# A change to a kernel

A Trainium2 kernel in Tile. Each change is traced through the code before it is run; then its result is given, and at the end why.

## The inputs

From the reference program:

~~~python
D_MODEL = 1024
BATCH = 1
SEQ = 1024
DEPTH = 2
HEAD_DIM = 64
ROPE_THETA = 10000.0
EPS = 1e-6
N_MIXERS = 2
DIL_GROUPS = ((128, 1), (512, 4), (2048, 16))
N_DIL_GROUPS = len(DIL_GROUPS)
DIL_HEADS = D_MODEL // HEAD_DIM
DIL_WIDTH = DIL_HEADS * HEAD_DIM
DIL_IN = 3 * N_DIL_GROUPS * DIL_WIDTH + DIL_WIDTH
DIFF_HEADS = D_MODEL // HEAD_DIM // 2
DIFF_QK_DIM = HEAD_DIM
DIFF_V_DIM = 2 * HEAD_DIM
DIFF_WIDTH = DIFF_HEADS * DIFF_V_DIM
DIFF_QK_WIDTH = 2 * DIFF_HEADS * DIFF_QK_DIM
DIFF_IN = 2 * DIFF_QK_WIDTH + 2 * DIFF_WIDTH
Q_BLOCK = 128
N_DIL_LAYERS = (DEPTH + 1) // 2
N_DIFF_LAYERS = DEPTH // 2
kernel_name = "hybrid_dilated_diff_attention_trunk"
_drawn_inputs = setup_inputs
def setup_inputs(seed: int = 0) -> dict:
    key = jax.random.key(seed)
    ks = jax.random.split(key, 12)
    f32 = jnp.float32
    x = jax.random.normal(ks[0], (BATCH, SEQ, D_MODEL), f32)
    norm_pre = 1.0 + 0.05 * jax.random.normal(ks[1], (DEPTH, D_MODEL), f32)
    norm_post = 1.0 + 0.05 * jax.random.normal(ks[2], (DEPTH, D_MODEL), f32)
    dil_w_in = jax.random.normal(ks[3], (N_DIL_LAYERS, D_MODEL, DIL_IN), f32) * D_MODEL ** -0.5
    dil_w_out = jax.random.normal(ks[4], (N_DIL_LAYERS, DIL_WIDTH, D_MODEL), f32) * DIL_WIDTH ** -0.5
    diff_w_in = jax.random.normal(ks[5], (N_DIFF_LAYERS, D_MODEL, DIFF_IN), f32) * D_MODEL ** -0.5
    diff_w_out = jax.random.normal(ks[6], (N_DIFF_LAYERS, DIFF_WIDTH, D_MODEL), f32) * DIFF_WIDTH ** -0.5
    diff_lambda_q1 = 0.1 * jax.random.normal(ks[7], (N_DIFF_LAYERS, DIFF_QK_DIM), f32)
    diff_lambda_k1 = 0.1 * jax.random.normal(ks[8], (N_DIFF_LAYERS, DIFF_QK_DIM), f32)
    diff_lambda_q2 = 0.1 * jax.random.normal(ks[9], (N_DIFF_LAYERS, DIFF_QK_DIM), f32)
    diff_lambda_k2 = 0.1 * jax.random.normal(ks[10], (N_DIFF_LAYERS, DIFF_QK_DIM), f32)
    diff_subln = 1.0 + 0.05 * jax.random.normal(ks[11], (N_DIFF_LAYERS, DIFF_V_DIM), f32)
    return {"x": x, "norm_pre": norm_pre, "norm_post": norm_post,
            "dil_w_in": dil_w_in, "dil_w_out": dil_w_out,
            "diff_w_in": diff_w_in, "diff_w_out": diff_w_out,
            "diff_lambda_q1": diff_lambda_q1, "diff_lambda_k1": diff_lambda_k1,
            "diff_lambda_q2": diff_lambda_q2, "diff_lambda_k2": diff_lambda_k2,
            "diff_subln": diff_subln}
def setup_inputs(seed=0):
    import zlib
    import numpy as np
    out = dict(_drawn_inputs(seed))
    spreads = {}
    factors = {'diff_lambda_q2': 23.962,
     'diff_lambda_k2': 46.168,
     'diff_lambda_q1': 8.0,
     'diff_lambda_k1': 8.0}
    for name, (base, spread) in spreads.items():
        noise = np.random.default_rng([zlib.crc32(name.encode()), seed]).standard_normal(out[name].shape)
        drawn = base * np.exp(spread * noise) if base else spread * noise
        out[name] = __import__('jax').numpy.asarray(drawn.astype(out[name].dtype))
    for name, factor in factors.items():
        out[name] = (out[name] * factor).astype(out[name].dtype)
    return out
~~~

## The kernel

This version passes the check below.

~~~python
import math
from contextlib import ExitStack
import numpy as np
import concourse.bass as bass
import concourse.tile as tile
from concourse import mybir
from concourse._compat import with_exitstack
F32 = mybir.dt.float32
F32R = mybir.dt.float32r
AF = mybir.ActivationFunctionType
ALU = mybir.AluOpType
AX = mybir.AxisListType
PSUM = bass.MemoryType.PSUM
DRAM = bass.MemoryType.DRAM
P = 128
T = 1024
D = 1024
KT = D // P
NB = T // P
HD = 64
NG = 3
EPS = 1e-6
NEG = -1.0e30
QSCALE = HD ** -0.5
LAMBDA_INIT = 0.8 - 0.6 * math.exp(-0.3 * 1)
SQ_SHIFT = 2.0 ** -32
SQ_CLAMP = 2.0 ** 72
SQ_LIMIT = 2.0 ** 64
LEAD0, RATE0, LATE0 = 1.9, 2.2, 2
LEAD1, RATE1, LATE1 = 2.2, 1.05, 2
def tables():
    tok = np.arange(T)
    expo = -np.arange(0, HD, 2, dtype=np.float32) / np.float32(HD)
    freqs = np.power(np.float32(10000.0), expo).astype(np.float32)
    ang = (tok.astype(np.float32)[None, :] * freqs[:, None]).astype(np.float32)
    cos, sin = np.cos(ang).astype(np.float32), np.sin(ang).astype(np.float32)
    sc = np.float32(QSCALE)
    cos = np.stack([cos * sc, cos * sc, cos, cos], axis=1).reshape(128, T)
    sin = np.stack([sin * sc, sin * sc, sin, sin], axis=1).reshape(128, T)
    def add(ok):
        return np.where(ok, 0.0, NEG).astype(np.float32)
    p = np.arange(128)
    prev = add(p[None, :] >= p[:, None])
    cur = add(p[None, :] <= p[:, None])
    pair = add((p[None, :] <= p[:, None]) & ((p[None, :] - p[:, None]) % 2 == 0))
    zero = np.zeros((128, 512), np.float32)
    return {
        "cos": np.ascontiguousarray(cos),
        "sin": np.ascontiguousarray(sin),
        "masks": np.ascontiguousarray(np.concatenate([prev, cur, pair], axis=1)),
        "maskd": np.ascontiguousarray(np.concatenate([zero, cur], axis=1)),
        "ident": np.eye(128, dtype=np.float32),
    }
@with_exitstack
def trunk(ctx: ExitStack, tc: tile.TileContext, a: dict, out: bass.AP):
    nc = tc.nc
    ctx.enter_context(tc.manual_schedule(engines={mybir.EngineType.PE}))
    x_v = a["x"][0].rearrange("(n p) c -> n p c", p=P)
    out_v = out[0].rearrange("(n p) c -> n p c", p=P)
    dram = ctx.enter_context(tc.tile_pool(name="dram", bufs=1, space=DRAM))
    v0_d = dram.tile([NG, 16, NB, P, P], F32, name="v0_d")
    v1_d = dram.tile([8, NB, P, 2 * P], F32, name="v1_d")
    st_d = dram.tile([16, NG, 2, T], F32, name="st_d")
    wt_d = dram.tile([16, NG, T], F32, name="wt_d")
    y_d = [dram.tile([KT, P, T], F32, name=f"y_d{l}") for l in range(2)]
    sil_d = [dram.tile([KT, P, T], F32, name=f"sil_d{l}") for l in range(2)]
    qk_d = dram.tile([32, 4, 2, 32, T], F32, name="qk_d")
    h1_d = dram.tile([NB, P, D], F32, name="h1_d")
    keep = ctx.enter_context(tc.tile_pool(name="keep", bufs=1))
    wp = ctx.enter_context(tc.tile_pool(name="wp", bufs=3))
    ps = ctx.enter_context(tc.tile_pool(name="ps", bufs=2, space=PSUM))
    XH = keep.tile([P, KT, T], F32R, name="XH")
    XL = keep.tile([P, KT, T], F32R, name="XL")
    ident = keep.tile([P, P], F32, name="ident")
    nc.sync.dma_start(ident, a["ident"])
    half_neg = keep.tile([P, 4], F32, name="half_neg")
    nc.vector.memset(half_neg, -0.5)
    def low(eng, o, full, hi):
        eng.tensor_tensor(o, full, hi.bitcast(F32), ALU.subtract)
    turn = [0]
    def alt():
        turn[0] += 1
        return nc.vector if turn[0] % 2 else nc.gpsimd
    def rstd(pool, ss, scale, tag):
        v = pool.tile([P, 1], F32, tag=tag + "v", name="v")
        r = pool.tile([P, 1], F32, tag=tag + "r", name="r")
        nc.vector.tensor_scalar(v, ss, scale, EPS, ALU.mult, ALU.add)
        nc.gpsimd.tensor_tensor(r, v, half_neg[:, 0:1], ALU.pow)
        return r
    def normed(pool, rows, g_b):
        ss = pool.tile([P, 1], F32, tag="ss", name="ss")
        xn = pool.tile([P, D], F32, tag="xn", name="xn")
        nc.scalar.activation(xn, rows, AF.Square, accum_out=ss)
        r = rstd(pool, ss, 1.0 / D, "pre")
        nc.vector.scalar_tensor_tensor(xn, rows, r, g_b, ALU.mult, ALU.mult)
        return xn
    def to_xt(xn, n, tag):
        for c in range(2):
            pt = ps.tile([P, 512], F32, tag=tag, name="pt_x")
            for j in range(4):
                kt = 4 * c + j
                nc.tensor.transpose(
                    out=pt[:, ts(j)], in_=xn[:, ts(kt)], identity=ident
                )
            src = pt.rearrange("p (j q) -> p j q", j=4)
            hi = XH[:, 4 * c : 4 * c + 4, ts(n)]
            nc.scalar.copy(hi, src)
            low(nc.vector, XL[:, 4 * c : 4 * c + 4, ts(n)], src, hi)
    def exp_table():
        tc.keep_in_program_order(nc.scalar.preload_act_table_set("exp_and_others"))
    def ts(j, w=P):
        return slice(j * w, (j + 1) * w)
    def bcast_row(pool, src, tag):
        t = pool.tile([P, D], F32, tag=tag, name=tag, bufs=1)
        nc.sync.dma_start(t, src.partition_broadcast(P))
        return t
    def raw_tile(shape):
        return wp.tile(shape, F32, tag="raw", name="raw", bufs=2)
    def w_tiles(shape):
        return (
            wp.tile(shape, F32R, tag="wh", name="wh"),
            wp.tile(shape, F32R, tag="wl", name="wl"),
        )
    def split(wh, wl, raw, eng=None):
        nc.scalar.copy(wh, raw)
        low(eng or alt(), wl, raw, wh)
    def w_cols(w, c0, nc_):
        return w[:, c0 : c0 + nc_].rearrange("(k p) c -> p k c", p=P)
    def load_cols(w, c0):
        raw = raw_tile([P, KT, P])
        nc.sync.dma_start(raw, w_cols(w, c0, P))
        return raw
    def v_unit(w, c0, xh_, xl_, dst):
        parts = []
        for c in range(2):
            raw = raw_tile([P, 4, 256])
            nc.sync.dma_start(
                raw, w[4 * c * P : 4 * (c + 1) * P, c0 : c0 + 256].rearrange("(k p) c -> p k c", p=P)
            )
            wh, wl = w_tiles([P, 4, 256])
            split(wh, wl, raw, nc.vector)
            parts.append((wh, wl))
        for b2 in range(NB // 2):
            pv = ps.tile([P, 512], F32, tag="pj", name="pv")
            k = 0
            for c in range(2):
                for e in range(2):
                    o = pv[:, ts(e, 256)]
                    for j in range(4):
                        wh, wl = (t[:, j, :] for t in parts[c])
                        xh, xl = (t[:, 4 * c + j, ts(2 * b2 + e)] for t in (xh_, xl_))
                        for l, r_ in ((xh, wh), (xh, wl), (xl, wh)):
                            nc.tensor.matmul(o, lhsT=l, rhs=r_, start=k == 0, stop=k == 6 * KT - 1,
                                             skip_group_check=True)
                            k += 1
                            yield 256
            dst(b2, pv)
    written = set()
    def qk_unit(pool, unit, w, cq, ck, sub=1, on_pool=False):
        raws = [load_cols(w, cq), load_cols(w, ck)]
        tiles = []
        for half in range(2):
            wh, wl = w_tiles([P, KT, P])
            for s, raw in enumerate(raws):
                src = raw.rearrange("p k (h e f) -> p k h e f", h=2, e=2)[:, :, :, half, :]
                dh = wh.rearrange("p k (f s h) -> p k s h f", s=2, h=2)[:, :, s]
                dl = wl.rearrange("p k (f s h) -> p k s h f", s=2, h=2)[:, :, s]
                split(dh, dl, src)
            tiles.append((wh, wl))
        r = pool.tile([P, 2, T], F32, tag="r", name="r", bufs=1)
        for c in range(2):
            tok = ts(c, 512)
            pp = []
            for half in range(2):
                o = ps.tile([P, 512], F32, tag="pj", name="pqk")
                yield from project(o, *tiles[half], tok)
                pp.append(o)
            nat = (lambda t: t) if sub == 1 else (lambda t: t.rearrange("p (a r) -> p a r", r=sub))
            put = lambda t: t.rearrange("p (r c a) -> p c a r", r=sub, c=2)[:, c]
            if sub == 1:
                put = lambda t: t[:, tok]
            x, eng = pp, nc.vector
            if on_pool:
                x, eng = [pool.tile([P, 512], F32, tag="x", name="x") for _ in range(2)], nc.gpsimd
                for i in range(2):
                    nc.scalar.copy(x[i], pp[i])
            t1, t2, t3, t4 = (
                pool.tile([P, 512], F32, tag="t", name="t", bufs=3 - on_pool) if i < 2 or not on_pool
                else x[i - 2] for i in range(4))
            eng.tensor_mul(t1, x[0], cos[:, tok])
            eng.tensor_mul(t3, x[0], sin[:, tok])
            eng.tensor_mul(t2, x[1], sin[:, tok])
            nc.gpsimd.tensor_sub(put(r[:, 0, :]), nat(t1), nat(t2))
            eng.tensor_mul(t4, x[1], cos[:, tok])
            nc.gpsimd.tensor_add(put(r[:, 1, :]), nat(t4), nat(t3))
        written.add(unit)
        for e in range(2):
            nc.sync.dma_start(qk_d[unit, :, e].rearrange("s f t -> f s t"), r[:, e, :])
    def heads_in(pool, unit, h):
        stack = []
        for s in range(2):
            t = pool.tile([P, T], F32, tag="qs", name="qs")
            src = qk_d[unit, 2 * s + h].rearrange("e f t -> (e f) t")
            for i in range(2):
                nc.sync.dma_start(t[64 * i : 64 * i + 64], src)
            stack.append(t)
        qs, ks = stack
        qh, ql, ka = (pool.tile([P, T], F32R, tag=t, name=t) for t in ("qh", "ql", "ka"))
        nc.scalar.copy(qh, qs)
        nc.scalar.copy(ka, ks)
        low(nc.gpsimd, ql, qs, qh)
        low(nc.vector, ka[64:], ks[64:], ka[64:])
        return qh, ql, ka
    def project(o, wh, wl, tok):
        k = 0
        for kt in range(KT):
            for l, r_ in ((wh, XH), (wh, XL), (wl, XH)):
                nc.tensor.matmul(o, lhsT=l[:, kt, :], rhs=r_[:, kt, tok], start=k == 0, stop=k == 3 * KT - 1)
                k += 1
                yield 512
    def gate_unit(pool, layer, w, c0, f, among_exp=False):
        raw = load_cols(w, c0)
        wh, wl = w_tiles([P, KT, P])
        split(wh, wl, raw)
        for c in range(2):
            o = ps.tile([P, 512], F32, tag="pj", name="pg")
            yield from project(o, wh, wl, ts(c, 512))
            s = pool.tile([P, 512], F32, tag="sil", name="sil", bufs=1 if among_exp else 3)
            if among_exp:
                nc.scalar.activation(s, o, AF.Exp, scale=-1.0)
                nc.vector.tensor_scalar_add(s, s, 1.0)
                for j in range(2):
                    nc.vector.reciprocal(s[:, ts(j, 256)], s[:, ts(j, 256)])
                nc.vector.tensor_mul(s, s, o)
            else:
                nc.scalar.activation(s, o, AF.Silu)
            nc.sync.dma_start(sil_d[layer][f, :, ts(c, 512)], s)
        written.add(("gate", layer, f))
    def run(gen):
        for _ in gen:
            pass
    class Filler:
        def __init__(self, gen):
            self.gen, self.credit = gen, 0.0
        def __call__(self, cycles):
            self.credit += cycles
            while self.gen is not None and self.credit > 0:
                try:
                    cost = next(self.gen)
                except StopIteration:
                    self.gen = None
                    return
                if cost is None:
                    self.credit = 0.0
                    return
                self.credit -= cost
        def until(self, unit):
            while unit not in written:
                self.credit -= next(self.gen)
        def rest(self):
            if self.gen is not None:
                run(self.gen)
                self.gen = None
    stored = set()
    def put_y(layer, kt, c, y):
        tok = ts(c, 512)
        if kt == KT - 1:
            nc.scalar.copy(XH[:, kt, tok], y)
            low(nc.vector, XL[:, kt, tok], y, XH[:, kt, tok])
        else:
            nc.sync.dma_start(y_d[layer][kt, :, tok], y)
            if c:
                stored.add((layer, kt))
    def out_block(n, banks, kt, wh, wl):
        for k, (l, r_) in enumerate(((XH, wh), (XH, wl), (XL, wh))):
            for c in range(2):
                nc.tensor.matmul(
                    banks[c], lhsT=l[:, kt, ts(n)], rhs=r_[:, ts(c, 512)],
                    start=kt == 0 and k == 0, stop=kt == KT - 1 and k == 2,
                )
                yield 512
    def out_banks(n):
        return [ps.tile([P, 512], F32, tag=("pj", "s", "pt")[n % 3], name="po") for _ in range(2)]
    def out_weights(pool, w, kt):
        raw = raw_tile([P, D])
        nc.sync.dma_start(raw, w[ts(kt), :])
        if pool is None:
            wh, wl = w_tiles([P, D])
        else:
            wh, wl = (pool.tile([P, D], F32R, tag=f"{t}{kt}", name=t, bufs=1) for t in ("owh", "owl"))
        split(wh, wl, raw)
        return wh, wl
    def out_first(layer, w, banks):
        banks += out_banks(0)
        for kt in range(KT - 1):
            while (layer, kt) not in stored:
                yield None
            yr = raw_tile([P, T])
            nc.sync.dma_start(yr, y_d[layer][kt])
            split(XH[:, kt, :], XL[:, kt, :], yr)
            yield from out_block(0, banks, kt, *out_weights(None, w, kt))
    RESIDENT = 6
    def out_rest(pool, w, banks, finish):
        later, ws = [], {}
        for blocks in ((1, 2), (3, 4), (5, 6), (7,)):
            bs = {n: out_banks(n) for n in blocks}
            for kt in range(KT):
                if kt < RESIDENT and kt not in ws:
                    ws[kt] = out_weights(pool, w, kt)
                wt = ws[kt] if kt in ws else out_weights(None, w, kt)
                if blocks[0] == 1 and kt == KT - 1:
                    run(out_block(0, banks, kt, *wt))
                    later.append(finish(0, *banks))
                for n in blocks:
                    run(out_block(n, bs[n], kt, *wt))
            ready, later = later, []
            for n in blocks:
                later.append(finish(n, *bs[n]))
            if blocks == (7,):
                return ready + later
            for f in ready:
                if f is not None:
                    f()
    def post_norm(pool, p0, p1, g_b, res):
        s2 = pool.tile([P, 2], F32, tag="s2", name="s2")
        ss = pool.tile([P, 1], F32, tag="pss", name="pss")
        t = pool.tile([P, D], F32, tag="pn", name="pn")
        for c, p_ in enumerate((p0, p1)):
            nc.scalar.activation(t[:, ts(c, 512)], p_, AF.Square, accum_out=s2[:, c : c + 1])
        nc.vector.tensor_add(ss, s2[:, 0:1], s2[:, 1:2])
        r = rstd(pool, ss, 1.0 / D, "post")
        for c, p_ in enumerate((p0, p1)):
            nc.vector.scalar_tensor_tensor(
                t[:, ts(c, 512)], p_, r, g_b[:, ts(c, 512)], ALU.mult, ALU.mult
            )
        nc.gpsimd.tensor_add(t, t, res)
        return t
    w0 = a["dil_w_in"][0]
    SUB = (1, 4, 8)
    def by_residue(t, sub):
        return t.rearrange("p (a r) -> p r a", r=sub)
    with tc.tile_pool(name="v0", bufs=3) as vp:
        XBH = vp.tile([P, KT, T], F32R, name="XBH", bufs=1)
        XBL = vp.tile([P, KT, T], F32R, name="XBL", bufs=1)
        def values0(g, quads):
            xh_, xl_ = (XH, XL) if g == 0 else (XBH, XBL)
            for qd in quads:
                def dst(b2, pv, qd=qd):
                    vs = vp.tile([P, 2, 4, 2, HD], F32R, tag="v", name="vs")
                    src = pv.rearrange("p (b h f) -> p (b h) f", b=2, h=4)
                    hi = vs.rearrange("p b h e f -> p (b h) e f")
                    nc.scalar.copy(hi[:, :, 0, :], src)
                    low(nc.vector, hi[:, :, 1, :], src, hi[:, :, 0, :])
                    for e in range(2):
                        nc.sync.dma_start(
                            v0_d[g, 4 * qd : 4 * qd + 4, 2 * b2 + e].rearrange("h k c -> k h c"),
                            vs[:, e].rearrange("p h e f -> p h (e f)").bitcast(F32),
                        )
                yield from v_unit(w0, 2 * NG * D + g * D + qd * 256, xh_, xl_, dst)
        def reorder(sub):
            for kt in range(KT):
                for i, (d_, s_) in enumerate(((XBH, XH), (XBL, XL))):
                    o = d_[:, kt, :].rearrange("p (r a) -> p r a", r=sub)
                    v = by_residue(s_[:, kt, :], sub).bitcast(F32)
                    if i == 0:
                        nc.scalar.copy(o, v)
                    else:
                        alt().tensor_copy(o, v)
        with tc.tile_pool(name="start", bufs=2) as sp:
            g_b = bcast_row(sp, a["norm_pre"][0], "g_b")
            v = values0(0, (0,))
            for n in range(NB):
                xb = sp.tile([P, D], F32, tag="xb", name="xb")
                nc.sync.dma_start(xb, x_v[n])
                to_xt(normed(sp, xb, g_b), n, "pt")
                if n >= 2 and n % 2 == 0:
                    for _ in range(48):
                        next(v)
            run(v)
        run(values0(0, (1,)))
        reorder(SUB[1])
        for f in range(4):
            run(gate_unit(vp, 0, w0, 3 * NG * D + f * P, f))
        run(values0(1, range(4)))
        reorder(SUB[2])
        for f in range(4, 8 - LATE0):
            run(gate_unit(vp, 0, w0, 3 * NG * D + f * P, f))
        run(values0(0, (2, 3)))
        run(values0(2, range(4)))
    cos = keep.tile([P, T], F32, name="cos")
    sin = keep.tile([P, T], F32, name="sin")
    nc.sync.dma_start(cos, a["cos"])
    nc.sync.dma_start(sin, a["sin"])
    exp_table()
    with tc.tile_pool(name="l0", bufs=2) as lp:
        masks = lp.tile([P, 384], F32, tag="masks", name="masks", bufs=1)
        nc.sync.dma_start(masks, a["masks"])
        mask = [masks[:, 0:256], masks[:, 0:256], masks[:, 256:384]]
        class Head:
            def __init__(self, pr, g, h):
                self.pr, self.g, self.h = pr, g, h
                self.pb, self.pt, self.parts = {}, {}, {}
            def load(self):
                self.fin = heads_in(lp, NG * self.pr + self.g, self.h)
                self.vt = lp.tile([P, NB, P], F32R, tag="v", name="vt")
                nc.sync.dma_start(
                    self.vt.bitcast(F32), v0_d[self.g, 2 * self.pr + self.h].rearrange("b k c -> k b c"))
            def column(self, b):
                return 4 * (b % 2) + b // 2 if self.g == 1 else b
            def keys(self, b):
                alone = self.g == 2 or (b == 0 if self.g == 0 else b % 2 == 0)
                return (b, 1) if alone else (b - 1, 2)
            def scores(self, c):
                qh, ql, ka = self.fin
                st = self.st
                sc = ps.tile([P, 512], F32, tag="s", name="sc")
                pm = lp.tile([P, 512], F32, tag="pm", name="pm", bufs=4)
                nm = lp.tile([P, 2], F32, tag="nm", name="nm")
                cost = 0
                jobs = []
                for b in (2 * c, 2 * c + 1):
                    k0, nk = self.keys(b)
                    w_ = nk * P
                    cols = slice(256 * (b % 2), 256 * (b % 2) + w_)
                    kv = ka[:, k0 * P : k0 * P + w_]
                    for k, q in enumerate((qh, ql)):
                        nc.tensor.matmul(sc[:, cols], lhsT=q[:, ts(b)], rhs=kv, start=k == 0, stop=k == 1)
                        cost += 256
                    for i in range(nk):
                        self.pb[b, k0 + i] = pm[:, cols.start + i * P : cols.start + (i + 1) * P]
                    jobs.append((b % 2, cols, w_, self.column(b)))
                for e, cols, w_, j in jobs:
                    m = mask[self.g]
                    nc.vector.tensor_tensor_reduce(
                        pm[:, cols], sc[:, cols], m[:, m.shape[1] - w_ :], 1.0, -3.0e38,
                        ALU.add, ALU.max, st[:, 0, j : j + 1])
                    nc.vector.tensor_scalar_mul(nm[:, e : e + 1], st[:, 0, j : j + 1], -1.0)
                    nc.scalar.activation(
                        pm[:, cols], pm[:, cols], AF.Exp, bias=nm[:, e : e + 1],
                        accum_out=st[:, 1, j : j + 1])
                return cost
            def transposes(self, c):
                tp = ps.tile([P, 512], F32, tag="pt", name="tp")
                n = 0
                for kb in (2 * c, 2 * c + 1):
                    for b in (kb, kb + 1):
                        if (b, kb) in self.pb:
                            self.pt[kb, b] = n
                            nc.tensor.transpose(out=tp[:, ts(n)], in_=self.pb.pop((b, kb)), identity=ident)
                            n += 1
                w_ = n * P
                ph = lp.tile([P, 512], F32R, tag="ph", name="ph")
                pl = lp.tile([P, 512], F32R, tag="pl", name="pl")
                nc.scalar.copy(ph[:, :w_], tp[:, :w_])
                low(nc.vector, pl[:, :w_], tp[:, :w_], ph[:, :w_])
                self.parts[c] = (ph, pl)
                return 256 * n
            def product(self, c):
                cost = 0
                if c == 0:
                    self.up = [None, None]
                for kb in (2 * c, 2 * c + 1):
                    for half in range(2):
                        qs = [b for b in range(4 * half, 4 * half + 4) if (kb, b) in self.pt]
                        if not qs:
                            continue
                        first = self.up[half] is None
                        if first:
                            self.up[half] = ps.tile([P, 512], F32, tag="u", name="up")
                        at = self.pt[kb, qs[0]]
                        for src in self.parts[c]:
                            nc.tensor.matmul(
                                self.up[half][:, (qs[0] - 4 * half) * P : (qs[-1] + 1 - 4 * half) * P],
                                lhsT=self.vt[:, kb, :], rhs=src[:, at * P : (at + len(qs)) * P],
                                start=first, stop=False, skip_group_check=True)
                            first = False
                            cost += 256
                if c % 2:
                    self.store(c // 2)
                return cost
            def store(self, half):
                up, g = self.up[half], self.g
                ul = lp.tile([HD, 512], F32, tag="ul", name="ul", bufs=1)
                nc.scalar.copy(ul, up[HD:, :])
                uo = self.u[HD * self.h : HD * self.h + HD, :]
                n_ = SUB[g] // 2
                v = uo[:, ts(half, 512)] if g == 0 else by_residue(uo, SUB[g])[:, n_ * half : n_ * (half + 1), :]
                o3 = (lambda t: t) if g == 0 else (lambda t: t.rearrange("p (r a) -> p r a", r=n_))
                nc.vector.tensor_add(v, o3(up[:HD, :]), o3(ul))
        def put_stats(pr, g, st):
            if g == 0:
                tp = ps.tile([P, 512], F32, tag="pt", name="tps")
                nc.tensor.transpose(out=tp[:32, :P], in_=st.rearrange("p h e b -> p (h e b)"), identity=ident)
                sr = lp.tile([32, P], F32, tag="sr", name="sr")
                nc.vector.tensor_copy(sr, tp[:32, :P])
            for h in range(2):
                for e in range(2):
                    row = st_d[2 * pr + h, g, e]
                    if g == 0:
                        nc.sync.dma_start(
                            row.rearrange("(b q) -> b q", b=8), sr[16 * h + 8 * e : 16 * h + 8 * e + 8, :])
                    elif g == 1:
                        nc.sync.dma_start(
                            row.rearrange("(f q r) -> q f r", f=2, r=4),
                            st[:, h, e, :].rearrange("p (f r) -> p f r", f=2))
                    else:
                        nc.sync.dma_start(row.rearrange("(q r) -> q r", r=8), st[:, h, e, :])
        def joint(pr):
            s = lp.tile([P, NG, 2, 16], F32, tag="js", name="js")
            for h in range(2):
                nc.sync.dma_start(
                    s[64 * h : 64 * h + 64],
                    st_d[2 * pr + h].rearrange("g e (p i) -> p g e i", i=16))
            m, den = s[:, :, 0, :], s[:, :, 1, :]
            mx = lp.tile([P, 16], F32, tag="jm", name="jm")
            e = lp.tile([P, NG, 16], F32, tag="je", name="je")
            nc.vector.tensor_max(mx, m[:, 0, :], m[:, 1, :])
            nc.vector.tensor_max(mx, mx, m[:, 2, :])
            for g in range(NG):
                nc.vector.tensor_sub(e[:, g, :], m[:, g, :], mx)
            nc.scalar.activation(e, e, AF.Exp)
            nc.vector.tensor_mul(den, den, e)
            nc.vector.tensor_add(mx, den[:, 0, :], den[:, 1, :])
            nc.vector.tensor_add(mx, mx, den[:, 2, :])
            nc.vector.reciprocal(mx, mx)
            for g in range(NG):
                nc.vector.tensor_mul(e[:, g, :], e[:, g, :], mx)
            for h in range(2):
                nc.sync.dma_start(
                    wt_d[2 * pr + h].rearrange("g (p i) -> p g i", i=16), e[64 * h : 64 * h + 64])
        def combine(pr, us):
            fill.until(("gate", 0, pr))
            for c in range(2):
                tok = ts(c, 512)
                for g in range(NG):
                    wb = lp.tile([P, 512], F32, tag="wb", name="wb", bufs=3)
                    for h in range(2):
                        nc.sync.dma_start(
                            wb[64 * h : 64 * h + 64], wt_d[2 * pr + h, g, tok].partition_broadcast(64))
                    alt().tensor_mul(us[g][:, tok], us[g][:, tok], wb)
                sil = lp.tile([P, 512], F32, tag="sil_in", name="sil_in", bufs=1)
                nc.sync.dma_start(sil, sil_d[0][pr, :, tok])
                y = us[0][:, tok]
                nc.gpsimd.tensor_add(y, y, us[1][:, tok])
                nc.gpsimd.tensor_add(y, y, us[2][:, tok])
                nc.vector.tensor_mul(y, y, sil)
                put_y(0, pr, c, y)
        units = [(pr, g) for pr in range(8) for g in range(NG)]
        def filler0():
            for i, (pr, g) in enumerate(units):
                yield from qk_unit(lp, i, w0, g * D + pr * P, NG * D + g * D + pr * P, SUB[g])
            for f in range(8 - LATE0, 8):
                yield from gate_unit(lp, 0, w0, 3 * NG * D + f * P, f, True)
            yield from out_first(0, a["dil_w_out"][0], banks)
        heads = [Head(pr, g, h) for pr, g in units for h in range(2)]
        us, stats = {}, {}
        banks = []
        fill = Filler(filler0())
        fill(LEAD0 * 96 * 512)
        fill.credit = 0.0
        fill.until(0)
        heads[0].load()
        nst = 4 * len(heads)
        for i in range(nst + 3):
            if i < nst:
                hd, c = heads[i // 4], i % 4
                if c == 0 and hd.h == 0:
                    stats[hd.pr, hd.g] = lp.tile([P, 2, 2, NB], F32, tag="st", name="st")
                    us[hd.pr, hd.g] = lp.tile([P, T], F32, tag="u", name="u", bufs=3)
                if c == 0:
                    hd.st, hd.u = stats[hd.pr, hd.g][:, hd.h], us[hd.pr, hd.g]
                if c == 1 and i // 4 + 1 < len(heads):
                    nxt = heads[i // 4 + 1]
                    fill.until(NG * nxt.pr + nxt.g)
                    nxt.load()
                fill(RATE0 * hd.scores(c))
            if 0 <= i - 2 < nst:
                hd, c = heads[(i - 2) // 4], (i - 2) % 4
                fill(RATE0 * hd.transposes(c))
                if c == 3 and hd.h == 1:
                    put_stats(hd.pr, hd.g, stats.pop((hd.pr, hd.g)))
                    if hd.g == NG - 1:
                        joint(hd.pr)
            if 0 <= i - 3 < nst:
                hd, c = heads[(i - 3) // 4], (i - 3) % 4
                fill(RATE0 * hd.product(c))
                if c == 3 and hd.h == 1 and hd.g == NG - 1:
                    combine(hd.pr, [us.pop((hd.pr, g)) for g in range(NG)])
        fill.rest()
    with tc.tile_pool(name="o0", bufs=2) as op:
        gp = bcast_row(op, a["norm_post"][0], "gp")
        gn = bcast_row(op, a["norm_pre"][1], "gn")
        def finish0(n, p0, p1):
            xb = op.tile([P, D], F32, tag="xb", name="xb")
            nc.sync.dma_start(xb, x_v[n])
            h = post_norm(op, p0, p1, gp, xb)
            nc.sync.dma_start(h1_d[n], h)
            xn = normed(op, h, gn)
            return lambda: to_xt(xn, n, "u")
        held = out_rest(op, a["dil_w_out"][0], banks, finish0)
        w1 = a["diff_w_in"][0]
        with tc.tile_pool(name="v1", bufs=3) as vp:
            ones = keep.tile([P, 1], F32, name="ones")
            nc.vector.memset(ones, 1.0)
            subln = keep.tile([P, 1], F32, name="subln")
            nc.sync.dma_start(subln, a["diff_subln"][0].rearrange("(d o) -> d o", o=1))
            nc.vector.tensor_scalar_mul(subln, subln, (1.0 - LAMBDA_INIT) * SQ_SHIFT)
            lqk = []
            for nm_ in ("q1", "k1", "q2", "k2"):
                t = vp.tile([P, HD], F32, tag="l" + nm_, name="l" + nm_, bufs=1)
                nc.sync.dma_start(t, a["diff_lambda_" + nm_][0].partition_broadcast(P))
                lqk.append(t)
            lsum = vp.tile([P, 2], F32, tag="lsum", name="lsum", bufs=1)
            for i in range(2):
                nc.vector.tensor_tensor_reduce(
                    lqk[2 * i], lqk[2 * i], lqk[2 * i + 1], 1.0, 0.0, ALU.mult, ALU.add, lsum[:, i : i + 1])
            nc.scalar.activation(lsum, lsum, AF.Exp)
            neg_lam = keep.tile([P, 1], F32, name="neg_lam")
            nc.vector.tensor_sub(neg_lam, lsum[:, 0:1], lsum[:, 1:2])
            nc.vector.tensor_scalar(neg_lam, neg_lam, LAMBDA_INIT, -1.0, ALU.add, ALU.mult)
            for v2 in range(4):
                def dst(b2, pv, v2=v2):
                    vs = vp.tile([P, 2, 2, 2, P], F32R, tag="v", name="vs")
                    src = pv.rearrange("p (b h f) -> p (b h) f", b=2, h=2)
                    hi = vs.rearrange("p b h e f -> p (b h) e f")
                    nc.scalar.copy(hi[:, :, 0, :], src)
                    low(nc.vector, hi[:, :, 1, :], src, hi[:, :, 0, :])
                    for e in range(2):
                        nc.sync.dma_start(
                            v1_d[2 * v2 : 2 * v2 + 2, 2 * b2 + e].rearrange("h k c -> k h c"),
                            vs[:, e].rearrange("p h e f -> p h (e f)").bitcast(F32),
                        )
                v = v_unit(w1, 2 * D + v2 * 256, XH, XL, dst)
                if v2 == 0:
                    for n, f in zip((96, 0, 48), held):
                        for _ in range(n):
                            next(v)
                        f()
                run(v)
            for f in range(8 - LATE1):
                run(gate_unit(vp, 1, w1, 3 * D + f * P, f))
    exp_table()
    with tc.tile_pool(name="l1", bufs=2) as lp:
        md = lp.tile([P, 640], F32, tag="md", name="md", bufs=1)
        nc.sync.dma_start(md, a["maskd"])
        class DiffHead:
            def __init__(self, h):
                self.h = h
                self.sq, self.r = {}, {}
                self.pm, self.pt, self.bank = {}, {}, [None, None]
            def load(self, part):
                fill.until(24 + self.h)
                if part == 0:
                    self.den = lp.tile([P, NB], F32, tag="den", name="den")
                    self.fin = []
                    self.vt = []
                    for j in range(2):
                        vt = lp.tile([P, 4, 2, P], F32R, tag="v", name="vt", bufs=3)
                        nc.sync.dma_start(
                            vt.bitcast(F32),
                            v1_d[self.h, 4 * j : 4 * j + 4].rearrange("b k (e c) -> k b e c", e=2))
                        self.vt.append(vt)
                self.fin.append(heads_in(lp, 24 + self.h, part))
            def scores(self, i, s):
                wq = (i + 1) * P
                qh, ql, ka = self.fin[s]
                pm = lp.tile([P, T], F32, tag=f"pm{s}", name=f"pm{s}", bufs=4 - 3 * s)
                mx = lp.tile([P, 4], F32, tag=f"mx{s}", name=f"mx{s}")
                den = self.den[:, i : i + 1] if s == 0 else mx[:, 3:4]
                nch = (wq + 511) // 512
                cost = 0
                for j in range(nch):
                    w_ = min(512, wq - 512 * j)
                    sc = ps.tile([P, 512], F32, tag="s", name="sc")
                    kv = ka[:, 512 * j : 512 * j + w_]
                    for k, q in enumerate((qh, ql)):
                        nc.tensor.matmul(sc[:, :w_], lhsT=q[:, ts(i)], rhs=kv, start=k == 0, stop=k == 1)
                        cost += max(w_, 256)
                    m_ = md[:, 640 - w_ :] if j == nch - 1 else md[:, :512]
                    nc.vector.tensor_tensor_reduce(
                        pm[:, 512 * j : 512 * j + w_], sc[:, :w_], m_, 1.0, -3.0e38,
                        ALU.add, ALU.max, mx[:, j : j + 1])
                if nch == 2:
                    nc.vector.tensor_max(mx[:, 0:1], mx[:, 0:1], mx[:, 1:2])
                nc.vector.tensor_scalar(
                    mx[:, 2:3], mx[:, 0:1], -1.0, (s - 1) * 10 * math.log(2.0), ALU.mult, ALU.add)
                nc.scalar.activation(pm[:, :wq], pm[:, :wq], AF.Exp, bias=mx[:, 2:3], accum_out=den)
                if s == 0:
                    self.pm[i] = pm
                else:
                    p0, k = self.pm[i], mx[:, 2:3]
                    nc.vector.reciprocal(den, den)
                    nc.vector.scalar_tensor_tensor(
                        k, den, neg_lam, self.den[:, i : i + 1], ALU.mult, ALU.mult)
                    nc.vector.scalar_tensor_tensor(
                        p0[:, :wq], pm[:, :wq], k, p0[:, :wq], ALU.mult, ALU.add)
                return cost
            def transposes(self, c, k2):
                tp = ps.tile([P, 512], F32, tag="pt", name="tp")
                ph = lp.tile([P, 512], F32R, tag="ph", name="ph")
                pl = lp.tile([P, 512], F32R, tag="pl", name="pl")
                spans, used = [], 0
                for kb in (2 * k2, 2 * k2 + 1):
                    qs = [i for i in (2 * c, 2 * c + 1) if i >= kb]
                    for e, i in enumerate(qs):
                        nc.tensor.transpose(
                            out=tp[:, ts(used + e)], in_=self.pm[i][:, ts(kb)], identity=ident)
                    spans.append((kb, used, len(qs)))
                    used += len(qs)
                w_ = used * P
                nc.scalar.copy(ph[:, :w_], tp[:, :w_])
                low(nc.vector, pl[:, :w_], tp[:, :w_], ph[:, :w_])
                self.pt[c, k2] = (ph, pl, spans)
                return 256 * used
            def product(self, c, k2):
                half = c // 2
                if c % 2 == 0 and k2 == 0:
                    self.bank[half] = ps.tile([P, 512], F32, tag="u", name="ob")
                oc = self.bank[half][:, ts(c % 2, 256)]
                ph, pl, spans = self.pt.pop((c, k2))
                cost = 0
                for kb, at, n in spans:
                    cols = slice(at * P, (at + n) * P)
                    for k, (e, src) in enumerate(((0, ph), (1, ph), (0, pl))):
                        nc.tensor.matmul(
                            oc[:, 256 - n * P :], lhsT=self.vt[kb // 4][:, kb % 4, e, :], rhs=src[:, cols],
                            start=kb == 0 and k == 0, stop=kb == 2 * c + 1 and k == 2,
                            skip_group_check=True)
                        cost += 256
                if c % 2 and k2 == c:
                    self.squares(half)
                return cost
            def squares(self, half):
                os_ = lp.tile([P, 512], F32, tag="os", name="os_")
                sq = lp.tile([P, 512], F32, tag="sq", name="sq")
                nc.scalar.copy(os_, self.bank[half])
                nc.vector.tensor_scalar(sq, os_, SQ_CLAMP, -SQ_CLAMP, ALU.min, ALU.max)
                nc.scalar.activation(sq, sq, AF.Square, scale=SQ_SHIFT)
                self.sq[half] = (os_, sq)
            def norm(self, half):
                sq = self.sq[half][1]
                sm = ps.tile([P, 512], F32, tag="pt", name="sm")
                for j in range(4):
                    nc.tensor.matmul(sm[:, j : j + 1], lhsT=sq[:, ts(j)], rhs=ones, start=True, stop=True)
                d2, v, r = (lp.tile([P, 4], F32, tag=f"n{t}", name=f"n{t}") for t in "dvr")
                den = self.den[:, ts(half, 4)]
                nc.vector.tensor_mul(d2, den, den)
                nc.vector.tensor_scalar_mul(v, d2, EPS * SQ_SHIFT * SQ_SHIFT)
                nc.vector.scalar_tensor_tensor(v, sm[:, 0:4], 1.0 / P, v, ALU.mult, ALU.add)
                nc.vector.scalar_tensor_tensor(d2, d2, SQ_LIMIT, sm[:, 0:4], ALU.mult, ALU.is_gt)
                nc.gpsimd.tensor_tensor(r, v, half_neg, ALU.pow)
                nc.vector.tensor_mul(r, r, d2)
                self.r[half] = r
                return 512
            def gate(self, half):
                fill.until(("gate", 1, self.h))
                os_, r = self.sq.pop(half)[0], self.r.pop(half)
                rt = ps.tile([P, 512], F32, tag="pt", name="rt")
                for j in range(4):
                    nc.tensor.transpose(
                        out=rt[:, ts(j)], in_=r[:, j : j + 1].to_broadcast([P, P]), identity=ident)
                nc.vector.scalar_tensor_tensor(os_, os_, subln, rt, ALU.mult, ALU.mult)
                sil = lp.tile([P, 512], F32, tag="sil_in", name="sil_in", bufs=1)
                nc.sync.dma_start(sil, sil_d[1][self.h, :, ts(half, 512)])
                nc.gpsimd.tensor_mul(os_, os_, sil)
                put_y(1, self.h, half, os_)
                return 1024
        def filler1():
            for h in range(8):
                yield from qk_unit(lp, 24 + h, w1, h * P, D + h * P, on_pool=True)
            for f in range(8 - LATE1, 8):
                yield from gate_unit(lp, 1, w1, 3 * D + f * P, f, True)
            yield from out_first(1, a["diff_w_out"][0], banks)
        heads = [DiffHead(h) for h in range(8)]
        banks = []
        fill = Filler(filler1())
        fill(LEAD1 * 96 * 512)
        fill.credit = 0.0
        fill.until(24)
        heads[0].load(0)
        heads[0].load(1)
        pairs = [(hd, c) for hd in heads for c in range(4)]
        norms = []
        for i in range(len(pairs) + 3):
            first, second = [], []
            if i < len(pairs):
                hd, c = pairs[i]
                for b in (2 * c, 2 * c + 1):
                    for s in range(2):
                        first.append(lambda hd=hd, b=b, s=s: hd.scores(b, s))
                if c >= 2 and hd.h < 7:
                    nxt = heads[hd.h + 1]
                    first.insert(2, lambda nxt=nxt, c=c: nxt.load(c - 2) or 0)
            if 0 <= i - 1 < len(pairs):
                hd, c = pairs[i - 1]
                for k2 in range(c + 2):
                    if k2 <= c:
                        second.append(lambda hd=hd, c=c, k2=k2: hd.transposes(c, k2))
                    if k2 >= 1:
                        second.append(lambda hd=hd, c=c, k2=k2: hd.product(c, k2 - 1))
                if c % 2:
                    norms.append((i + 1, lambda hd=hd, c=c: hd.norm(c // 2)))
                    norms.append((i + 2, lambda hd=hd, c=c: hd.gate(c // 2)))
            for n, f in [v for v in norms if v[0] == i]:
                second.insert(len(second) // 2, f)
                norms.remove((n, f))
            jobs = sorted(
                [((j + 0.5) / len(l) * (0.55, 1.0)[k], k, f)
                 for k, l in enumerate((first, second)) for j, f in enumerate(l)],
                key=lambda v: v[:2])
            for _, _, job in jobs:
                fill(RATE1 * job())
        fill.rest()
    with tc.tile_pool(name="o1", bufs=2) as op:
        gp = bcast_row(op, a["norm_post"][1], "gp")
        def finish1(n, p0, p1):
            hb = op.tile([P, D], F32, tag="hb", name="hb")
            nc.sync.dma_start(hb, h1_d[n])
            o = post_norm(op, p0, p1, gp, hb)
            nc.sync.dma_start(out_v[n], o)
        out_rest(op, a["diff_w_out"][0], banks, finish1)
_INS = ["x", "norm_pre", "norm_post", "dil_w_in", "dil_w_out", "diff_w_in", "diff_w_out",
        "diff_lambda_q1", "diff_lambda_k1", "diff_lambda_q2", "diff_lambda_k2", "diff_subln"]
_OUT = (1, T, D)
def kernel(**inputs):
    import concourse.bacc as bacc
    from concourse.bass_utils import run_bass_kernel_spmd
    nc = bacc.Bacc("TRN2", target_bir_lowering=False, num_devices=1)
    arrays, aps = {}, {}
    host = {n: np.ascontiguousarray(inputs[n]) for n in _INS}
    host.update(tables())
    for name, arr in host.items():
        arrays[f"in_{name}_dram"] = arr
        aps[name] = nc.dram_tensor(
            f"in_{name}_dram", arr.shape, mybir.dt.from_np(arr.dtype), kind="ExternalInput").ap()
    out = nc.dram_tensor("out_0_dram", _OUT, F32, kind="ExternalOutput").ap()
    with tile.TileContext(nc, schedule_with_timeline_sim=True) as tc:
        trunk(tc, aps, out)
    r = run_bass_kernel_spmd(nc, [arrays], core_ids=[0])
    return r.results[0]["out_0_dram"]
TCARGS=dict(schedule_with_timeline_sim=True)
~~~

## The check

Each version is built for the chip and then run in the instruction-level simulator with its race detector on. The run must end, and the outputs must be finite and agree with the reference within bounds. A version can fail by a data race, a semaphore race, a deadlock, NaN or inf, wrong values, a read of memory that it has not written, or a refusal by the build. The simulator fills memory that was never written with NaN and refuses most reads of bytes that still belong to an earlier tile. Tile gives a tile its slot at its first write; tiles of one tag take their slots in the order in which the code first writes them, while other ready work may be reordered; a deadlock over slots is found when the kernel is built.

## Change 1, to the kernel above

~~~diff
--- before.py
+++ after.py
@@ -185,7 +185,7 @@
                 for i in range(2):
                     nc.scalar.copy(x[i], pp[i])
             t1, t2, t3, t4 = (
-                pool.tile([P, 512], F32, tag="t", name="t", bufs=3 - on_pool) if i < 2 or not on_pool
+                pool.tile([P, 512], F32, tag="t", name="t") if i < 2 or not on_pool
                 else x[i - 2] for i in range(4))
             eng.tensor_mul(t1, x[0], cos[:, tok])
             eng.tensor_mul(t3, x[0], sin[:, tok])
@@ -227,11 +227,13 @@
             yield from project(o, wh, wl, ts(c, 512))
             s = pool.tile([P, 512], F32, tag="sil", name="sil", bufs=1 if among_exp else 3)
             if among_exp:
+                t = pool.tile([P, 512], F32, tag="t", name="t")
                 nc.scalar.activation(s, o, AF.Exp, scale=-1.0)
-                nc.vector.tensor_scalar_add(s, s, 1.0)
-                for j in range(2):
-                    nc.vector.reciprocal(s[:, ts(j, 256)], s[:, ts(j, 256)])
-                nc.vector.tensor_mul(s, s, o)
+                nc.scalar.copy(t, o)
+                nc.gpsimd.tensor_scalar(s, s, 1.0, None, ALU.add)
+                for j in range(4):
+                    nc.vector.reciprocal(s[:, ts(j)], s[:, ts(j)])
+                nc.gpsimd.tensor_mul(s, s, t)
             else:
                 nc.scalar.activation(s, o, AF.Silu)
             nc.sync.dma_start(sil_d[layer][f, :, ts(c, 512)], s)
@@ -303,6 +305,7 @@
     def out_rest(pool, w, banks, finish):
         later, ws = [], {}
         for blocks in ((1, 2), (3, 4), (5, 6), (7,)):
+            ready, later = later, []
             bs = {n: out_banks(n) for n in blocks}
             for kt in range(KT):
                 if kt < RESIDENT and kt not in ws:
@@ -313,7 +316,6 @@
                     later.append(finish(0, *banks))
                 for n in blocks:
                     run(out_block(n, bs[n], kt, *wt))
-            ready, later = later, []
             for n in blocks:
                 later.append(finish(n, *bs[n]))
             if blocks == (7,):
@@ -392,7 +394,8 @@
     nc.sync.dma_start(cos, a["cos"])
     nc.sync.dma_start(sin, a["sin"])
     exp_table()
-    with tc.tile_pool(name="l0", bufs=2) as lp:
+    early0 = tc.tile_pool(name="early0", bufs=2, side="right")
+    with tc.tile_pool(name="l0", bufs=2) as lp, early0 as ep:
         masks = lp.tile([P, 384], F32, tag="masks", name="masks", bufs=1)
         nc.sync.dma_start(masks, a["masks"])
         mask = [masks[:, 0:256], masks[:, 0:256], masks[:, 256:384]]
@@ -401,7 +404,7 @@
                 self.pr, self.g, self.h = pr, g, h
                 self.pb, self.pt, self.parts = {}, {}, {}
             def load(self):
-                self.fin = heads_in(lp, NG * self.pr + self.g, self.h)
+                self.fin = heads_in(ep, NG * self.pr + self.g, self.h)
                 self.vt = lp.tile([P, NB, P], F32R, tag="v", name="vt")
                 nc.sync.dma_start(
                     self.vt.bitcast(F32), v0_d[self.g, 2 * self.pr + self.h].rearrange("b k c -> k b c"))
@@ -548,9 +551,9 @@
         units = [(pr, g) for pr in range(8) for g in range(NG)]
         def filler0():
             for i, (pr, g) in enumerate(units):
-                yield from qk_unit(lp, i, w0, g * D + pr * P, NG * D + g * D + pr * P, SUB[g])
+                yield from qk_unit(ep, i, w0, g * D + pr * P, NG * D + g * D + pr * P, SUB[g])
             for f in range(8 - LATE0, 8):
-                yield from gate_unit(lp, 0, w0, 3 * NG * D + f * P, f, True)
+                yield from gate_unit(ep, 0, w0, 3 * NG * D + f * P, f, True)
             yield from out_first(0, a["dil_w_out"][0], banks)
         heads = [Head(pr, g, h) for pr, g in units for h in range(2)]
         us, stats = {}, {}
@@ -587,7 +590,7 @@
                 if c == 3 and hd.h == 1 and hd.g == NG - 1:
                     combine(hd.pr, [us.pop((hd.pr, g)) for g in range(NG)])
         fill.rest()
-    with tc.tile_pool(name="o0", bufs=2) as op:
+    with tc.tile_pool(name="ow0", bufs=1, side="right") as owp, tc.tile_pool(name="o0", bufs=2) as op:
         gp = bcast_row(op, a["norm_post"][0], "gp")
         gn = bcast_row(op, a["norm_pre"][1], "gn")
         def finish0(n, p0, p1):
@@ -597,7 +600,7 @@
             nc.sync.dma_start(h1_d[n], h)
             xn = normed(op, h, gn)
             return lambda: to_xt(xn, n, "u")
-        held = out_rest(op, a["dil_w_out"][0], banks, finish0)
+        held = out_rest(owp, a["dil_w_out"][0], banks, finish0)
         w1 = a["diff_w_in"][0]
         with tc.tile_pool(name="v1", bufs=3) as vp:
             ones = keep.tile([P, 1], F32, name="ones")
@@ -640,7 +643,8 @@
             for f in range(8 - LATE1):
                 run(gate_unit(vp, 1, w1, 3 * D + f * P, f))
     exp_table()
-    with tc.tile_pool(name="l1", bufs=2) as lp:
+    early1 = tc.tile_pool(name="early1", bufs=2, side="right")
+    with tc.tile_pool(name="l1", bufs=2) as lp, early1 as ep:
         md = lp.tile([P, 640], F32, tag="md", name="md", bufs=1)
         nc.sync.dma_start(md, a["maskd"])
         class DiffHead:
@@ -660,7 +664,7 @@
                             vt.bitcast(F32),
                             v1_d[self.h, 4 * j : 4 * j + 4].rearrange("b k (e c) -> k b e c", e=2))
                         self.vt.append(vt)
-                self.fin.append(heads_in(lp, 24 + self.h, part))
+                self.fin.append(heads_in(ep, 24 + self.h, part))
             def scores(self, i, s):
                 wq = (i + 1) * P
                 qh, ql, ka = self.fin[s]
@@ -767,9 +771,9 @@
                 return 1024
         def filler1():
             for h in range(8):
-                yield from qk_unit(lp, 24 + h, w1, h * P, D + h * P, on_pool=True)
+                yield from qk_unit(ep, 24 + h, w1, h * P, D + h * P, on_pool=True)
             for f in range(8 - LATE1, 8):
-                yield from gate_unit(lp, 1, w1, 3 * D + f * P, f, True)
+                yield from gate_unit(ep, 1, w1, 3 * D + f * P, f, True)
             yield from out_first(1, a["diff_w_out"][0], banks)
         heads = [DiffHead(h) for h in range(8)]
         banks = []
@@ -811,14 +815,14 @@
             for _, _, job in jobs:
                 fill(RATE1 * job())
         fill.rest()
-    with tc.tile_pool(name="o1", bufs=2) as op:
+    with tc.tile_pool(name="ow1", bufs=1, side="right") as owp, tc.tile_pool(name="o1", bufs=2) as op:
         gp = bcast_row(op, a["norm_post"][1], "gp")
         def finish1(n, p0, p1):
             hb = op.tile([P, D], F32, tag="hb", name="hb")
             nc.sync.dma_start(hb, h1_d[n])
             o = post_norm(op, p0, p1, gp, hb)
             nc.sync.dma_start(out_v[n], o)
-        out_rest(op, a["diff_w_out"][0], banks, finish1)
+        out_rest(owp, a["diff_w_out"][0], banks, finish1)
 _INS = ["x", "norm_pre", "norm_post", "dil_w_in", "dil_w_out", "diff_w_in", "diff_w_out",
         "diff_lambda_q1", "diff_lambda_k1", "diff_lambda_q2", "diff_lambda_k2", "diff_subln"]
 _OUT = (1, T, D)
~~~

### Trace

1. The diff in order.
 - `qk_unit`: tag "t" loses `bufs=3 - on_pool`, so its slot count becomes the pool's default.
 - `gate_unit`, `among_exp` branch: a new [128, 512] tile of tag "t". `o` is copied there by ScalarE, the add and final product go to GpSimd, and the reciprocal is cut into four 128-column pieces.
 - `out_rest`: `ready, later = later, []` moves to the top of the block loop.
 - Layer 0: a new pool `early0` (bufs=2, right side) takes the `heads_in`, `qk_unit` and `gate_unit` tiles.
 - `ow0`: a new pool with bufs=1 for the resident output weights.
 - Layer 1: `early1` and `ow1`, in the same way.

2. The "t" tag in layer 0. `filler0` calls `qk_unit(ep, i, w0, ..., SUB[g])`, with `on_pool` left False. The old count was 3 - 0 = 3. The new call names no count, and `ep` is opened with `bufs=2`, so "t" has two slots. The condition `i < 2 or not on_pool` is true for all four i, so t1, t2, t3 and t4 are four separate tiles of this tag. Can two slots carry them?

3. The first trip is unit 0, c = 0, sub = 1, `eng` = `nc.vector`, `x` = `pp`. A slot is taken at first write, and the writes come in this order:
 - `eng.tensor_mul(t1, x[0], cos[:, tok])`: t1 takes slot A.
 - `eng.tensor_mul(t3, x[0], sin[:, tok])`: t3 takes slot B.
 - `eng.tensor_mul(t2, x[1], sin[:, tok])`: t2 needs a third slot or a released one.

 t1's only reader is `nc.gpsimd.tensor_sub(put(r[:, 0, :]), nat(t1), nat(t2))`, which also reads t2. t1 therefore cannot be released before t2 is written. t3's only reader is `nc.gpsimd.tensor_add(put(r[:, 1, :]), nat(t4), nat(t3))`, which reads t4. t4 is first written after t2 in the same tag, and it needs a slot too.

4. Can reordering open this? Tiles of one tag are first written in code order: t1, t3, t2, t4. If t4 could somehow go before t2, it would still need a slot while t1 and t3 hold both. Neither release can happen without one more slot, because the sub needs t2 and the add needs t4. The cycle is t2's write → t1's release → the sub → t2's write. It depends on no timing.

5. The old count as a cross-check. With three slots, t1, t3 and t2 occupy A, B and C. The sub then runs and frees A and C, t4 takes one of them, and the add runs. Three is exactly the peak, so the removed argument was carrying layer 0.

6. Is the path reached? `fill(LEAD0 * 96 * 512)` has a credit of about 93,389. A qk unit yields 2 × 2 × 24 matmuls of 512, or 49,152 cycles. The lead therefore passes through unit 0, both values of c included, and `fill.until(0)` requires it in any case. `heads[0].load()` reads `qk_d[0]`, which needs `r`, which needs the sub and the add. None of the attention's scores can be computed without them.

7. Layer 1 and "t". There `on_pool=True`, so the old count was 3 - 1 = 2, equal to the default of `early1`. Only t1 and t2 are of tag "t"; t3 is `x[1]` and t4 is `x[0]`, by `x[i - 2]` with i = 2 giving t3 = x[0] and i = 3 giving t4 = x[1].

8. Step 7 named t3 and t4 the wrong way round before its last clause: t3 is x[0], t4 is x[1]. The write of t3 over x[0] follows t1's read of it in code. The write of t4 over x[1] follows t2's read. Two slots hold t1 and t2 here: the sub frees both, and the add frees the x tiles. This layer's count is unchanged.

9. `gate_unit`. The new `t` is written whole by `nc.scalar.copy(t, o)` before `nc.gpsimd.tensor_mul(s, s, t)` reads it. The Trainium skill's PSUM page says that GpSimd cannot touch PSUM. Both GpSimd operations take only s and t, which are SBUF tiles, and `o` is read by ScalarE alone, so the operands are legal. The four reciprocal pieces cover 4 × 128 = 512 columns. The values are unchanged: s = o / (1 + exp(-o)). The single `t` per trip is freed by the product and fits two slots.

10. `out_rest` in layer 0. Blocks (1, 2): `ready` = [], `later` = [f0] from the kt = 7 branch, then f1 and f2. Blocks (3, 4): `ready` = [f0, f1, f2], run after these blocks' matmuls. Blocks (5, 6): `ready` = [f3, f4]. Block (7): `ready` = [f5, f6], `later` = [f7], so three closures still return for `zip((96, 0, 48), held)`.

 Does the third pending `xn` (tag "xn", two slots) lock? xn2 waits for f0's transposes, which on the manually ordered PE follow the matmuls of blocks 3 and 4. Those need the "pj" banks of block 0 and the "s" banks of block 1, freed by `post_norm` 0 and 1, which do not need xn2. Then f0 frees an xn slot. Block 5 needs the "pt" banks of block 2, freed by `post_norm` 2, which also precedes its `normed`. No cycle appears.

 f0 writes XH columns `ts(0)`, while the later blocks read only `ts(n)` of their own n.

11. Pools. `early0` and `early1` are entered with their layer's pool and left with it. `qk_unit` and `heads_in` take no tile from `lp`, and every `heads_in` tag keeps two slots. In layer 0 the "t" slots fall from 3 × 2 KiB to 2 × 2 KiB and nothing else grows, so space gets no tighter. The o0 and o1 weights keep one slot per tag. The effect of `side="right"` on addresses is not among the printed lines, and the verdict does not lean on it.

12. Ranking. One fault was found, and it is certain: four tiles of tag "t" in layer 0, with three needed live, on two slots. It is met in the first qk unit, while the kernel is being scheduled. The gate rewrite, the moved swap and the pool split show no earlier failure. The forecast is a slot deadlock found by the build.

Verdict before the run: it deadlocks (chance of passing: 3 in 100).

### Result

The version deadlocked.

~~~text
DeadlockException: Deadlock detected!
Tile vt_3928 (needed by I-3929, InstDMACopy from kernel.py::409) is waiting for a slot of tag 'v' of pool 'l0' (bufs=2); all of that tag's slots are held by vt_3711, vt_3746.
Tile sil_in_5060 (needed by I-5061, InstDMACopy from kernel.py::545) is waiting for a slot of tag 'sil_in' (without tag= or offset=, a tile's tag is its name) of pool 'l0' (bufs=1); all of that tag's slots are held by sil_in_5042.
Tile t_3509 (needed by I-3514, InstTensorTensor from kernel.py::192) is waiting for a slot of tag 't' (without tag= or offset=, a tile's tag is its name) of pool 'early0' (bufs=2); all of that tag's slots are held by t_3508, t_3510.
Tile pqk_3543 (needed by I-3544, InstMatmult from kernel.py::218) is waiting for a slot of tag 'pj' of pool 'ps' (bufs=2); all of that tag's slots are held by pqk_3483, pqk_3518.
Tile raw_4163 (needed by I-4164, InstDMACopy from kernel.py::131) is waiting for a slot of tag 'raw' (without tag= or offset=, a tile's tag is its name) of pool 'wp' (bufs=2); all of that tag's slots are held by raw_3790, raw_3792.
Tile wh_3794 (needed by I-3796, InstTensorCopy from kernel.py::125) is waiting for a slot of tag 'wh' (without tag= or offset=, a tile's tag is its name) of pool 'wp' (bufs=3); all of that tag's slots are held by wh_3451, wh_3584, wh_3590.
If the tiles on a line above must be live at the same time, raise bufs= for their tag or give some of them another tag.
  line 841, in kernel: with tile.TileContext(nc, schedule_with_timeline_sim=True) as tc:
~~~

## Trying a fix

Step 3 of the trace found this fault. In the message t_3508 and t_3510 are t1 and t3, holding both slots of tag 't' in 'early0'; t_3509 is t2. Three slots are needed there, named alike by `gate_unit`, which shares the tag.

~~~diff
--- before.py
+++ after.py
@@ -186,5 +186,5 @@
                     nc.scalar.copy(x[i], pp[i])
             t1, t2, t3, t4 = (
-                pool.tile([P, 512], F32, tag="t", name="t") if i < 2 or not on_pool
+                pool.tile([P, 512], F32, tag="t", name="t", bufs=3 - on_pool) if i < 2 or not on_pool
                 else x[i - 2] for i in range(4))
             eng.tensor_mul(t1, x[0], cos[:, tok])
@@ -228,5 +228,5 @@
             s = pool.tile([P, 512], F32, tag="sil", name="sil", bufs=1 if among_exp else 3)
             if among_exp:
-                t = pool.tile([P, 512], F32, tag="t", name="t")
+                t = pool.tile([P, 512], F32, tag="t", name="t", bufs=3 - layer)
                 nc.scalar.activation(s, o, AF.Exp, scale=-1.0)
                 nc.scalar.copy(t, o)
~~~

With t1, t3 and t2 in three slots, the subtraction frees two and t4 takes one. `3 - layer` gives 3 and 2, matching `3 - on_pool` in each layer. The added slot costs 2 KiB, which returns layer 0 to its passing total; `early0` and `ow0` each need about 48 KiB. The remaining risk is a fault hidden behind the build: the right-side pools, the gate's GpSimd operations or the third pending `xn`. None shows in the code. Chance of passing: 88 in 100.

The patched version passed the check.

The patched version passed, so three slots end the deadlock and no second fault hid behind it; it was not run on a chip. The patch cures the fault for the check and gives up only the change's dropped count; pools, gate and moved swap stay. The gate's `bufs=3 - layer` was not tested alone, so the run does not prove it necessary. A tag of its own for that tile would keep its count apart from that of `qk_unit`, at more space; that was not run.

## Why change 1 failed

A first write can never get a slot when every slot of its tag is held by a tile whose release waits, directly or through other work, for that same write. In layer 0 `qk_unit` needs three slots to avoid this, since each of its two readers of "t" takes two tiles and the writes alternate between the readers. Before the change `bufs=3 - on_pool` supplied exactly three; the pool's default of 2 serves only layer 1, where t3 and t4 reuse the x tiles.

On a chip. The build stops while the instructions are being ordered, so no program exists and nothing reaches a chip.

The trace in hindsight. Steps 2 to 4 decided it, and the message shows the same holders and waiter.

Step 7 is false in "t3 is `x[1]` and t4 is `x[0]`": `x[i - 2]` gives t3 = x[0] and t4 = x[1], as step 8 corrects.

The recounted numbers hold: 1.9 × 96 × 512 is about 93,389, one unit is 96 × 512 = 49,152, and three closures return from `out_rest`.

Step 11 left the addresses of `side="right"` open. The patched version keeps that pool split, the moved swap and the GpSimd gate, so its run settles those doubts for the check.

To carry over. When a change drops a per-tag `bufs=` or moves a tag to another pool, work out the new count for each caller's flags, then walk the first writes in code order and see, for each tile that finds no free slot, whether some holder can be released without waiting for that tile. A release that stands later in the code is enough if nothing it waits for needs the new tile, as with the third `xn` in step 10.
